# A change to a kernel

A Trainium2 kernel in Tile. Each change is traced through the code before it is run; then its result is given, and at the end why.

## The inputs

From the reference program:

~~~python
D_MODEL = 1024
BATCH = 1
SEQ = 128
DEPTH = 1
DEC_BATCH = 1
DEC_SEQ = 1024
PAST_LEN = 128
GRID_W = 64
CHUNK = 128
D_G = 1024
G_HEADS = 8
G_DIM = D_G // G_HEADS
D_RNN = 1024
LRU_HEADS = 16
LRU_DIM = D_RNN // LRU_HEADS
CONV_W = 4
CONV_PAD_L = 2
LRU_C = 8.0
D_FF = 4 * D_MODEL
N_MOD = 6
EPS = 1e-6
SPLITS = [D_G, 2 * D_G, 2 * D_G + D_RNN, 2 * D_G + 2 * D_RNN, 2 * D_G + 2 * D_RNN + D_MODEL]
IN_COLS = 2 * D_G + 2 * D_RNN + 2 * D_MODEL
kernel_name = "hybrid_gmlp_rglru_diffusion_step"
_drawn_inputs = setup_inputs
def setup_inputs(seed: int = 0) -> dict:
    key = jax.random.key(seed)
    ks = jax.random.split(key, 32)
    nrm = lambda k, s, sc: jax.random.normal(k, s, jnp.float32) * sc
    p_lam = jax.random.uniform(ks[20], (DEPTH, 2, D_RNN), jnp.float32, 0.9, 0.999)
    return {
        'x_prompt': nrm(ks[0], (BATCH, SEQ, D_MODEL), 1.0),
        'x_sample': nrm(ks[1], (DEC_BATCH, DEC_SEQ, D_MODEL), 1.0),
        'state_lru': nrm(ks[2], (DEC_BATCH, DEPTH, 2, D_RNN), 0.5),
        'c': nrm(ks[3], (DEC_BATCH, D_MODEL), 1.0),
        'c_ctx': nrm(ks[4], (D_MODEL,), 1.0),
        'w_ada': nrm(ks[5], (DEPTH, D_MODEL, N_MOD * D_MODEL), 0.5 * D_MODEL ** -0.5),
        'b_ada': nrm(ks[6], (DEPTH, N_MOD * D_MODEL), 0.01),
        'g_pre_mix': 1.0 + nrm(ks[7], (DEPTH, D_MODEL), 0.05),
        'g_post_mix': 1.0 + nrm(ks[8], (DEPTH, D_MODEL), 0.05),
        'g_pre_mlp': 1.0 + nrm(ks[9], (DEPTH, D_MODEL), 0.05),
        'g_post_mlp': 1.0 + nrm(ks[10], (DEPTH, D_MODEL), 0.05),
        'w_in': nrm(ks[11], (DEPTH, D_MODEL, IN_COLS), D_MODEL ** -0.5),
        'g_sgu': 1.0 + nrm(ks[12], (DEPTH, D_G), 0.05),
        'w_sp': nrm(ks[13], (DEPTH, G_HEADS, CHUNK, CHUNK), CHUNK ** -0.5),
        'b_sp': 1.0 + nrm(ks[14], (DEPTH, G_HEADS, CHUNK), 0.05),
        'conv_w': nrm(ks[15], (DEPTH, CONV_W, D_RNN), CONV_W ** -0.5),
        'conv_b': nrm(ks[16], (DEPTH, D_RNN), 0.01),
        'w_ra': nrm(ks[17], (DEPTH, 2, LRU_HEADS, LRU_DIM, LRU_DIM), LRU_DIM ** -0.5),
        'b_ra': nrm(ks[18], (DEPTH, 2, D_RNN), 0.1),
        'w_ri': nrm(ks[19], (DEPTH, 2, LRU_HEADS, LRU_DIM, LRU_DIM), LRU_DIM ** -0.5),
        'b_ri': nrm(ks[21], (DEPTH, 2, D_RNN), 0.1),
        'lam': jnp.log(p_lam) - jnp.log1p(-p_lam),
        'w_br_g': nrm(ks[22], (DEPTH, D_G, D_MODEL), D_G ** -0.5),
        'w_br_r': nrm(ks[23], (DEPTH, D_RNN, D_MODEL), D_RNN ** -0.5),
        'w_out': nrm(ks[24], (DEPTH, D_MODEL, D_MODEL), D_MODEL ** -0.5),
        'w_ff1': nrm(ks[25], (DEPTH, D_MODEL, D_FF), D_MODEL ** -0.5),
        'w_ff2': nrm(ks[26], (DEPTH, D_FF, D_MODEL), D_FF ** -0.5),
    }
def setup_inputs(seed=0):
    import zlib
    import numpy as np
    out = dict(_drawn_inputs(seed))
    spreads = {}
    factors = {'state_lru': 7.429,
     'g_post_mix': 4.33,
     'g_pre_mlp': 3.628,
     'g_post_mlp': 4.108,
     'g_sgu': 7.947,
     'b_sp': 8.0,
     'b_ra': 2.868}
    for name, (base, spread) in spreads.items():
        noise = np.random.default_rng([zlib.crc32(name.encode()), seed]).standard_normal(out[name].shape)
        drawn = base * np.exp(spread * noise) if base else spread * noise
        out[name] = __import__('jax').numpy.asarray(drawn.astype(out[name].dtype))
    for name, factor in factors.items():
        out[name] = (out[name] * factor).astype(out[name].dtype)
    return out
~~~

## The kernel

This version passes the check below. Parts that the changes do not touch are left out, as marked.

~~~python
from contextlib import ExitStack
import concourse.bass as bass
import concourse.tile as tile
from concourse import mybir
from concourse._compat import with_exitstack
from concourse.bass_isa import ReduceOp
F32 = mybir.dt.float32
F32R = mybir.dt.float32r
AF = mybir.ActivationFunctionType
ALU = mybir.AluOpType
PSUM = bass.MemoryType.PSUM
P = 128
D = 1024
KT = D // P
NS = 1024
NP = 128
NT = NS + NP
NTT = NT // P
CW = 384
NC3 = NT // CW
SLOTS = 48
V_CW, V_CB, V_BG, V_LAM, V_H0 = 0, 32, 40, 72, 88
V_GPM, V_GSG, V_C, V_GPL, V_BADA = 104, 112, 120, 136, 144
NV = 192
@with_exitstack
def tile_layer(ctx: ExitStack, tc: tile.TileContext, x, vec, rows, bsp, w_spT, ident_in, w_ada1, w_ada, w_in, w_gate,
               w_br_g, w_br_r, w_out, w_ff1, w_ff2, y_p, y_s, st_out):
    nc = tc.nc
    pe, act, dve, pool, sp = nc.tensor, nc.scalar, nc.vector, nc.gpsimd, nc.sync
    ctx.enter_context(tc.manual_schedule())
    cp = ctx.enter_context(tc.tile_pool(name="cp", bufs=1))
    up = ctx.enter_context(tc.tile_pool(name="up", bufs=SLOTS))
    cnt = [0]
    def U(name, dt=F32, shape=(P, NT)):
        cnt[0] += 1
        return up.tile(list(shape), dt, tag="u", name=f"{name}_{cnt[0]}")
    def C(name, shape, dt=F32):
        return cp.tile(list(shape), dt, tag=name, name=name)
    def f32(t):
        return t.bitcast(F32)
    def split(src, name, shape=(P, NT), eng=None):
        hi, lo = U(name + "h", F32R, shape), U(name + "l", F32R, shape)
        act.activation(hi, src, AF.Copy)
        (eng or dve).tensor_tensor(lo, src, f32(hi), op=ALU.subtract)
        return hi, lo
    def chunks(ap):
        return ap.rearrange("p (c n) -> p c n", c=NC3)
    d_mr = [tc.dram_tile([P, NT], F32, name=f"d_mr{j}") for j in range(KT)]
    d_yr = [tc.dram_tile([P, NT], F32, name=f"d_yr{j}") for j in range(KT - 1)]
    d_x1 = [tc.dram_tile([P, D], F32, name=f"d_xa{t}") for t in range(NTT)]
    d_mod = [[tc.dram_tile([1, D], F32, name=f"d_mod{m}{v}") for v in range(2)] for m in range(4)]
    V = C("V", [P, NV])
    ident = C("ident", [P, P])
    sp.dma_start(V, vec)
    sp.dma_start(ident, ident_in)
    expo = C("expo", [P, 16])
    pool.memset(expo, -0.5)
    sil = C("sil", [P, KT, 2])
    tmp16 = C("tmp16", [P, KT, 2])
    cv = V[:, V_C:V_C + 16].rearrange("p (v k) -> p k v", v=2)
    act.activation(tmp16, cv, AF.Tanh, scale=0.5)
    dve.scalar_tensor_tensor(sil, tmp16, 1.0, cv, op0=ALU.add, op1=ALU.mult)
    dve.tensor_scalar(sil, sil, 0.5, None, op0=ALU.mult)
    def rsqrt_mean(dst, ss, eps):
        pool.tensor_scalar(ss, ss, 1.0 / D, eps, op0=ALU.mult, op1=ALU.add)
        pool.tensor_tensor(dst, ss, expo[:, :dst.shape[-1]], op=ALU.pow)
    w_in_cols = {"u": 0, "xr": 16, "gr": 24, "ga": 32, "gb": 40}
    stream = []
    for j in range(KT):
        stream += [("xr", j), ("gr", j)]
    stream += [("gb", 0), ("gb", 1), ("gb", 2), ("gb", 3), ("gb", 4)]
    for j in range(KT):
        stream += [("br", j)] + ([("gb", j + 5)] if j + 5 < KT else [])
    stream += [("ga", j) for j in range(KT)]
    stream += [("u", j) for j in range(KT)]
    stream += [("bg", j) for j in range(KT)]
    stream += [("f1", j) for j in range(32)]
    def wsrc(kind, j):
        if kind in w_in_cols:
            return w_in[w_in_cols[kind] + j]
        return {"br": w_br_r, "bg": w_br_g, "f1": w_ff1}[kind][j]
    wraw, wconv, wopen = {}, {}, {}
    wpos = [0]
    def w_load(i):
        if i < len(stream) and i not in wraw:
            t = U("wr", F32, (P, D))
            sp.dma_start(t, wsrc(*stream[i]))
            wraw[i] = t
    def w_hi(i, eng=None):
        if i < len(stream) and i not in wconv:
            w_load(i)
            raw = wraw.pop(i)
            wraw[i] = None
            hi, lo = U("wh", F32R, (P, D)), U("wl", F32R, (P, D))
            if eng is None:
                act.activation(hi, raw, AF.Copy)
            else:
                eng.tensor_copy(hi, raw)
            wconv[i] = (hi, lo)
            wopen[i] = raw
    def w_lo(i, eng=None):
        if i in wopen:
            hi, lo = wconv[i]
            (eng or dve).tensor_tensor(lo, wopen.pop(i), f32(hi), op=ALU.subtract)
    def w_convert(i):
        w_hi(i)
        w_lo(i)
    def w_next(kind, j, ahead=True, load=True):
        i = wpos[0]
        assert stream[i] == (kind, j), (stream[i], kind, j)
        w_convert(i)
        wpos[0] += 1
        if load:
            w_load(i + 1)
            w_load(i + 2)
        if ahead:
            w_convert(i + 1)
        return wconv.pop(i)
    def kmm(ps, W, X, k, passes, cs=range(NC3)):
        for p in passes:
            w, v = ((W[0], 0), (W[0], 1), (W[1], 0))[p]
            for c in cs:
                pe.matmul(ps(c), w[:, k * P:(k + 1) * P], X[k][v](c), start=k == 0 and p == 0, stop=k == KT - 1 and p == 2)
    def colmm(ps, W, X, cs=range(NC3), ks=range(KT), between=None, at=()):
        n = 0
        for k in ks:
            for p in range(3):
                kmm(ps, W, X, k, (p,), cs)
                n += NC3
                if between is not None and n in at:
                    next(between)
    def acc(t):
        return lambda c: t[:, c * CW:(c + 1) * CW]
    A1B1 = C("A1B1", [P, 16, 2])
    B1, A1 = A1B1[:, 0:8, :], A1B1[:, 8:16, :]
    ss0, r0 = C("ss0", [P, 16]), C("r0", [P, 16])
    xT = [U("xT") for k in range(KT)]
    silp = U("silp", F32, (P, KT, P))
    pool.memset(silp, 0.0)
    dve.tensor_copy(silp[:, :, 0:2], sil)
    sils = U("sils", F32R, (P, KT, P))
# ... lines 142 to 145 left out
    for t in range(NTT):
        xt.append(U("x", F32, (P, D)))
        sp.dma_start(xt[t], x[t * P:(t + 1) * P, :])
    def ada1_load(g):
        for k in range(KT):
            wa[g, k] = U("wa", F32, (P, D))
            sp.dma_start(wa[g, k], w_ada1[g, k])
    ada1_load(0)
    def ada1_split(g, k, eng=None):
        return split(wa.pop((g, k)), "wa", (P, D), eng)
    def ada1_whole(k, pm):
        w = wa.pop((0, k))
        for q in range(2):
            pe.matmul(pm[q], silp[:, k, :], w[:, q * 512:(q + 1) * 512], start=k == 0, stop=False)
    def ada1(k, pm, w):
        for q in range(2):
            for i in range(2):
                pe.matmul(pm[q], sils[:, k, :], w[i][:, q * 512:(q + 1) * 512], start=k == 0 and i == 0,
                          stop=k == KT - 1 and i == 1)
    def ada1_rows(pm):
        mrow = U("mrow", F32, (4, 2, 512))
        dve.tensor_copy(mrow[:, 0, :], pm[0][:4, :])
        act.activation(mrow[:, 1, :], pm[1][:4, :], AF.Copy)
        return mrow
    def ada1_cols(g, mrow, pmt):
        for i in range(8):
            pe.transpose(pmt[:, i * 4:i * 4 + 4], mrow[:, i // 4, i % 4 * P:(i % 4 + 1) * P], ident[:4, :4])
        o = A1B1.rearrange("p (m g k) v -> p m g k v", m=2, g=2)[:, :, g]
        pt = pmt[:, :32].rearrange("p (m k w v) -> p m k w v", m=2, k=4, w=2)
        bias = V[:, V_BADA:V_BADA + 16].rearrange("p (m g k) -> p m g k", m=2, g=2)[:, :, g]
        dve.tensor_tensor(o, pt[:, :, :, 0], bias.unsqueeze(3).to_broadcast([P, 2, 4, 2]), op=ALU.add)
        dve.tensor_tensor(o, o, pt[:, :, :, 1], op=ALU.add)
        gain = V[:, V_GPM + g * 4:V_GPM + g * 4 + 4].unsqueeze(2).to_broadcast([P, 4, 2])
        dve.scalar_tensor_tensor(o[:, 1], o[:, 1], 1.0, gain, op0=ALU.add, op1=ALU.mult)
# ... lines 180 to 182 left out
    def small():
        lam = V[:, V_LAM:V_LAM + 16]
        act.activation(e1, lam, AF.Abs)
        act.activation(e1, e1, AF.Exp, scale=-1.0)
        dve.tensor_scalar(s1, e1, 2.0, None, op0=ALU.add)
        dve.reciprocal(s1, s1)
# ... lines 189 to 201 left out
    pq = pqs.enter_context(tc.tile_pool(name="pq", bufs=2, space=PSUM, reuse_waits="tile"))
    def P1(name):
        cnt[0] += 1
        return pq.tile([P, 512], F32, tag="p1", name=f"{name}_{cnt[0]}")
    pm1 = [P1("pm") for q in range(2)]
    def warm_up(n):
        for i in range(n):
            pe.matmul(pm1[0], sils[:, 0, :], sils[:, :4, :].rearrange("p k n -> p (k n)"), start=True, stop=True)
    with tc.tile_pool(name="p0", bufs=2, space=PSUM, reuse_waits="tile") as p0:
# ... lines 211 to 214 left out
        def x_norm(t):
            act.activation(junk[:, :D], xt[t], AF.Square, accum_out=ss0[:, t:t + 1])
            rsqrt_mean(r0[:, t:t + 1], ss0[:, t:t + 1], 1e-6)
        def x_scale(t):
            dve.tensor_scalar(xt[t], xt[t], r0[:, t:t + 1], None, op0=ALU.mult)
        pts = {}
        def x_transpose(c, ks):
            for k in ks:
                pts[c, k] = p0.tile([P, CW], F32, tag="pt", name=f"pt{c}_{k}", bufs=4)
                for t in range(3):
                    pe.transpose(pts[c, k][:, t * P:(t + 1) * P], xt[3 * c + t][:, k * P:(k + 1) * P], ident)
        def x_evict(c, ks):
            for k in ks:
                o, pt = xT[k][:, c * CW:(c + 1) * CW], pts.pop((c, k))
                if k % 3 == 1:
                    act.activation(o, pt, AF.Copy)
                else:
                    dve.tensor_copy(o, pt)
        pm = [p0.tile([P, 512], F32, tag="pm", name=f"pm{q}", bufs=2) for q in range(2)]
# ... lines 234 to 267 left out
        pmt = p0.tile([P, CW], F32, tag="pt", name="pmt", bufs=4)
        ada1_cols(0, mrow, pmt)
        warm_up(9)
    with tc.tile_pool(name="pa", bufs=2, space=PSUM, reuse_waits="tile") as pa:
        bank3 = [0]
        def P3(name):
            cnt[0] += 1
            bank3[0] ^= 1
            return pa.tile([P, NC3, 512], F32, tag=f"p3{bank3[0]}", name=f"{name}_{cnt[0]}", bufs=1)
        def pc(t):
            return lambda c: t[:, c, :CW]
        hT, X = [], []
        def modulate(k):
            h, hi, lo = xT[k], U("hh", F32R), U("hl", F32R)
            for v, s in ((0, slice(0, NS)), (1, slice(NS, NT))):
                A, B = A1[:, k, v:v + 1], B1[:, k, v:v + 1]
                for c in (slice(0, CW), slice(CW, NS)) if (k, v) == (0, 0) else (s,):
                    act.activation(hi[:, c], h[:, c], AF.Identity, scale=A, bias=B)
                dve.tensor_scalar(h[:, s], h[:, s], A, B, op0=ALU.mult, op1=ALU.add)
            dve.tensor_tensor(lo, h, f32(hi), op=ALU.subtract)
            xT[k] = None
            hT.append((hi, lo))
            X.append((acc(hi), acc(lo)))
        W0, W1 = w_next("xr", 0, ahead=False, load=False), w_next("gr", 0, ahead=False, load=False)
        px, pg = P3("xr"), P3("gr")
        def ada1_step(ks):
            for k in ks:
                ada1(k, pm1, ada1_split(1, k, pool if k % 2 else None))
        both = ((px, W0), (pg, W1))
        modulate(0)
        modulate(1)
        def k_both(k):
            for passes in ((0, 2), (1,)):
                for ps, W in both:
                    kmm(pc(ps), W, X, k, passes)
# ... lines 303 to 305 left out
        modulate(2)
        colmm(pc(px), W0, X, ks=(2,))
        ada1_step((4, 5))
        modulate(3)
# ... lines 310 to 315 left out
        modulate(4)
        colmm(pc(px), W0, X, ks=(3,))
        colmm(pc(pg), W1, X, ks=(3,))
        k_both(4)
        del mrow, silp, sils, pm
        for k in range(5, KT):
            modulate(k)
            colmm(pc(px), W0, X, ks=(k,))
            colmm(pc(pg), W1, X, ks=(k,))
        del W0, W1
        w_convert(2)
        def gate_hi(j):
            raw = U("gwr", F32, (P, 512))
            sp.dma_start(raw, w_gate[j])
            w = U("gw", F32R, (P, 1024))
            pool.tensor_copy(w[:, :512], raw)
            return raw, w
        def gate_lo(raw, w):
            dve.tensor_tensor(w[:, 512:], raw, f32(w[:, :512]), op=ALU.subtract)
            return w
        def col_matmul(kind, j, between=None, at=(), ahead=False):
            W = w_next(kind, j, ahead=ahead)
            ps = P3(kind)
            colmm(pc(ps), W, X, between=between, at=at)
            return ps
        def xr_evict(ps):
            xr = U("xr")
            act.activation(chunks(xr), ps[:, :, :CW], AF.Copy)
            return xr
        def conv(j, xr):
            xc = U("xc")
            w = lambda k: V[:, V_CW + k * 8 + j:V_CW + k * 8 + j + 1]
            dve.tensor_scalar(xc, xr, w(2), V[:, V_CB + j:V_CB + j + 1], op0=ALU.mult, op1=ALU.add)
            for s, e in ((0, NS), (NS, NT)):
                for k, d in ((0, -2), (1, -1), (3, 1)):
                    a, b = max(s, s - d), min(e, e - d)
                    dve.scalar_tensor_tensor(xc[:, a:b], xr[:, a + d:b + d], w(k), xc[:, a:b], op0=ALU.mult, op1=ALU.add)
            return xc
        def gates(j, gw, xs):
            th = []
            def steps():
                for d in range(2):
                    th.extend([U("th"), U("th")])
                    for h in range(2):
                        ps = P3("g")
                        bank3[0] ^= 1
                        i = d * 2 + h
                        for w in range(2):
                            for c in range(NC3):
                                pe.matmul(ps[:, c, :CW], gw[:, w * 512 + i * P:w * 512 + (i + 1) * P], acc(xs[h])(c),
                                          start=w == 0, stop=w == 1)
                        col = (d * KT + j) * 2 + h
                        o = slice(h * 64, h * 64 + 64)
                        for g in range(2):
                            q = slice(g * 64, g * 64 + 64)
                            act.activation(chunks(th[2 * d + (g ^ h)][o, :]), ps[q, :, :CW], AF.Tanh, scale=0.5,
                                           bias=hbg[q, col:col + 1])
                        yield
            return th, steps()
        def head_hi(xc, xs, h):
            o = slice(h * 64, h * 64 + 64)
            act.activation(xs[h][o, :], xc[o, :], AF.Copy)
        def head_lo(xc, xs):
            for h in range(2):
                o, r = slice(h * 64, h * 64 + 64), slice(64 - h * 64, 128 - h * 64)
                dve.tensor_tensor(xs[h][r, :], xc[o, :], f32(xs[h][o, :]), op=ALU.subtract)
        def decay_tanh(j, th, d):
            tp = U("tp")
            c = slice(d * 8 + j, d * 8 + j + 1)
            act.activation(tp, th[2 * d], AF.Tanh, scale=sp2[:, c], bias=sp2[:, c])
            return tp
        def decay_exp(j, th, d):
            c = slice(d * 8 + j, d * 8 + j + 1)
            act.activation(th[2 * d], th[2 * d], AF.Exp, scale=sp4n[:, c], bias=sp4n[:, c])
        def decay(th, tps):
            for d in range(2):
                a = th[2 * d]
                dve.scalar_tensor_tensor(a, a, 1.0, tps[d], op0=ALU.add, op1=ALU.mult)
                dve.tensor_scalar(a, a, -1.0, 1.0, op0=ALU.mult, op1=ALU.add)
        def norm_act(tps):
            ms = [U("m") for d in range(2)]
            for d in range(2):
                act.activation(ms[d], tps[d], AF.Sqrt, scale=0.25)
            return ms
        def scan(j, d, xc, th, m):
            a, thi = th[2 * d], th[2 * d + 1]
            dve.scalar_tensor_tensor(m, m, 2.5e-7, xc, op0=ALU.max, op1=ALU.mult)
            dve.scalar_tensor_tensor(m, thi, 1.0, m, op0=ALU.add, op1=ALU.mult)
            dve.scalar_tensor_tensor(m, a, 1.0, m, op0=ALU.add, op1=ALU.mult)
            for s, e in ((0, NS), (NS, NT)):
                init = V[:, V_H0 + d * 8 + j:V_H0 + d * 8 + j + 1] if s == 0 else 0.0
                o, aa, bb = thi[:, s:e], a[:, s:e], m[:, s:e]
                if d:
                    o, aa, bb = o[:, ::-1], aa[:, ::-1], bb[:, ::-1]
                dve.tensor_tensor_scan(o, aa, bb, init, op0=ALU.mult, op1=ALU.add)
            last = NS if d else NT - 1
            pool.tensor_copy(states[:, d * 8 + j:d * 8 + j + 1], thi[:, last:last + 1])
        def finish(j, th, eng):
            h = th[1]
            eng.tensor_tensor(h, h, th[3], op=ALU.add)
            y = U("yr")
            eng.tensor_tensor(y, h, gg.pop(j), op=ALU.mult)
            if j + 1 < KT:
                pool.dma_start(d_yr[j], y)
            else:
                yr[j] = y
        def gelu(ps):
            gg = U("gg")
            act.activation(chunks(gg), ps[:, :, :CW], AF.Gelu_apprx_tanh)
            return gg
        def gb_tanh(ps):
            t = U("tb")
            act.activation(chunks(t), ps[:, :, :CW], AF.Tanh, scale=0.5)
            return t
        yr, yrs = {}, []
        warm = C("warm", [P, 1])
        pool.memset(warm, 0.0)
        gg, xcs, tb = {}, {}, {}
        def yr_load(js):
            for j in js:
                yr[j] = U("yrl")
                sp.dma_start(yr[j], d_yr[j])
        def yr_split(js):
            for j in js:
                yrs.append(split(yr.pop(j), "yr"))
        raw, gw = gate_hi(0)
        w_hi(3)
        w_lo(3)
        small()
        gate_lo(raw, gw)
        xr = xr_evict(px)
        gg[0] = gelu(pg)
        del px, pg
        xc = conv(0, xr)
        xs = [U("xs", F32R), U("xs", F32R)]
        for h in range(2):
            head_hi(xc, xs, h)
        head_lo(xc, xs)
        pgr = prev = steps = late = None
        def inner(steps, j, th, tps, nxt):
            next(steps)
            if nxt:
                head_hi(*nxt, 0)
            yield
            next(steps)
            if nxt:
                head_hi(*nxt, 1)
            yield
            for s in steps:
                yield
        for j in range(KT + 1):
            more = j + 1 < KT
            kx, kg = ((("xr", j + 1), ("gr", j + 1)) if more else (("gb", 2 * (j + 1 - KT)), ("gb", 2 * (j + 1 - KT) + 1)))
            if pgr and j < KT:
                gg[j] = gelu(pgr)
            px = col_matmul(*kx, between=steps, at=(12, 30))
            if prev:
                xcp, thp, tps = prev
                for d in range(2):
                    tps.append(decay_tanh(j - 1, thp, d))
                for d in range(2):
                    decay_exp(j - 1, thp, d)
            if more:
                xr = xr_evict(px)
                xcn = conv(j + 1, xr)
                nxt = xcn, [U("xs", F32R), U("xs", F32R)]
            else:
                tb[kx[1]] = gb_tanh(px)
                nxt = None
            if prev:
                ms, tpp = norm_act(tps), tps
            act.activation(warm, warm, AF.Gelu_apprx_tanh)
            if j < KT:
                th, steps = gates(j, gw, xs)
                steps = inner(steps, j, th, [], nxt)
                del xs
            else:
                steps = None
            del px
            pgr = col_matmul(*kg, between=steps, at=(30, 54))
            i = wpos[0]
            w_hi(i, pool)
            w_lo(i)
            w_hi(i + 1, pool)
            if more:
                raw, gw = gate_hi(j + 1)
            if late:
                finish(*late)
                late = None
            if prev:
                decay(thp, tpp)
                scan(j - 1, 0, xcp, thp, ms[0])
                del tpp
            w_lo(i + 1)
            if more:
                gate_lo(raw, gw)
                del raw
                head_lo(*nxt)
            if prev:
                scan(j - 1, 1, xcp, thp, ms[1])
                late = j - 1, thp, pool if j < KT else dve
                del xcp, thp, ms
            if j == KT - 1:
                yr_load(range(3))
                tb[1] = gb_tanh(pgr)
                yr_split(range(3))
            if j < KT:
                prev = xc, th, []
                del th
            if more:
                xc, xs = nxt
            del nxt
        yr_load(range(3, KT - 1))
        tb[3] = gb_tanh(pgr)
        finish(*late)
        del xc, prev, pgr, xr, gw, xcn, steps, late, tps
        yr_split(range(3, KT - 1))
        tb[4] = gb_tanh(col_matmul("gb", 4))
        yr_split((KT - 1,))
        pst = P1("pst")
        pe.transpose(pst[:16, :P], states, ident)
        sto = C("sto", [16, P])
        act.activation(sto, pst[:16, :P], AF.Copy)
        sp.dma_start(st_out, sto)
        rowt = {}
        def ada_load(m, k):
            raw = U("wa", F32, (P, D))
            sp.dma_start(raw, w_ada[k * P:(k + 1) * P, (2 + m) * D:(3 + m) * D])
            return raw
        ada_ready = {}
        ada_sums, ada_rows = [], []
        def ada_row():
            for m, v, t in ada_rows:
                sp.dma_start(d_mod[m][v], t[0:1, :])
            ada_rows.clear()
            if ada_sums:
                m, v, t = ada_sums.pop(0)
                o = U("adr", F32, (P, D))
                pool.partition_all_reduce(o, t, P, ReduceOp.add)
                ada_rows.append((m, v, o))
        def ada_steps():
            raws = [ada_load(0, k) for k in range(2)]
            yield
            for i in range(16):
                m = i // 4
                if i % 4 == 0:
                    a = [U("ada", F32, (P, D)) for v in range(2)]
                for k, raw in enumerate(raws):
                    for v in range(2):
                        sc = sil[:, i % 4 * 2 + k, v:v + 1]
                        if i % 4 == 0 and k == 0:
                            dve.tensor_scalar(a[v], raw, sc, None, op0=ALU.mult)
                        else:
                            dve.scalar_tensor_tensor(a[v], raw, sc, a[v], op0=ALU.mult, op1=ALU.add)
                raws, raw = None, None
# ... lines 571 to 575 left out
                yield
        ada = ada_steps()
        next(ada)
        wv = {}
        def wv_load(h, k):
            raw = U("wvr", F32, (P, 512))
            sp.dma_start(raw, w_in[48 + h * 4 + k // 2, :, (k % 2) * 512:(k % 2 + 1) * 512])
            w = U("wv", F32R, (P, 1024))
            act.activation(w[:, :512], raw, AF.Copy)
            dve.tensor_tensor(w[:, 512:], raw, f32(w[:, :512]), op=ALU.subtract)
            wv[h, k] = w
        Y = [(acc(h), acc(l)) for h, l in yrs]
        for j in range(KT):
            W = w_next("br", j)
            ps = P3("br")
            colmm(pc(ps), W, Y)
            mr = U("mr")
            dve.scalar_tensor_tensor(chunks(mr), chunks(tb.pop(j)), 1.0, ps[:, :, :CW], op0=ALU.add, op1=ALU.mult)
            sp.dma_start(d_mr[j], mr)
            ada_row()
            next(ada)
            if j + 5 < KT:
                tb[j + 5] = gb_tanh(col_matmul("gb", j + 5, ahead=True))
                ada_row()
                next(ada)
        del Y, yrs, mr
        tha = []
        def ga_matmul(j):
            W = w_next("ga", j)
            ps = P3("ga")
            colmm(pc(ps), W, X)
            t = U("ta")
            act.activation(chunks(t), ps[:, :, :CW], AF.Tanh, scale=0.5)
            tha.append(t)
        ga_matmul(0)
        ada_row()
        next(ada)
        for k in range(4):
            wv_load(0, k)
        ga_matmul(1)
        for k in range(4, KT):
            wv_load(0, k)
        ada_row()
        next(ada)
        vt = []
        ssv, rv = C("ssv", [P, KT, NTT]), C("rv", [P, 16])
        for h in range(2):
            vt += [U("v", F32, (P, NTT, P)) for g in range(4)]
            for t in range(NTT):
                if h == 0 and t < KT:
                    wv_load(1, t)
                ps = P1("pv")
                for k in range(KT):
                    xh, xl = hT[k][0][:, t * P:(t + 1) * P], hT[k][1][:, t * P:(t + 1) * P]
                    pe.matmul(ps, xh, wv[h, k][:, :512], start=k == 0, stop=False)
                    pe.matmul(ps, xh, wv[h, k][:, 512:], start=False, stop=False)
                    pe.matmul(ps, xl, wv[h, k][:, :512], start=False, stop=k == KT - 1)
                for g in range(4):
                    act.activation(vt[h * 4 + g][:, t, :], ps[:, g * P:(g + 1) * P], AF.Gelu_apprx_tanh)
            for g in range(h * 4, h * 4 + 4):
                jk = U("jk", F32, (P, NTT, P))
                act.activation(jk, vt[g], AF.Square)
                dve.reduce_sum(ssv[:, g, :], jk, axis=mybir.AxisListType.X)
        wv.clear()
        ssum = C("ssum", [P, NTT])
        wsp = U("wsp", F32, (P, KT, P))
        sp.dma_start(wsp, w_spT)
        bspt = U("bsp", F32, (P, KT, P))
        sp.dma_start(bspt, bsp.to_broadcast([P, KT * P]).rearrange("p (g q) -> p g q", g=KT))
        for j in range(2, KT):
            ga_matmul(j)
            ada_row()
            next(ada, None)
            if j == 2:
                dve.reduce_sum(ssum, ssv.rearrange("p g t -> p t g"), axis=mybir.AxisListType.X)
                rsqrt_mean(rv[:, :NTT], ssum, 1e-6)
            for g in ((0, 1, 2) if j == 2 else (j,)):
                dve.tensor_tensor(vt[g], vt[g], rv[:, :NTT].unsqueeze(2).to_broadcast([P, NTT, P]), op=ALU.mult)
        yg, ygs = [], []
        def yg_split(gs):
            for g in gs:
                ygs.append(split(yg[g], "yg"))
                yg[g] = None
        for g in range(KT):
            pss = P3("s")
            for n in range(NTT):
                pe.matmul(pss[:, n // 3, (n % 3) * P:(n % 3 + 1) * P], vt[g][:, n, :], wsp[:, g, :], start=True, stop=True)
            vt[g] = None
            s = U("s")
            act.activation(chunks(s), pss[:, :, :CW], AF.Copy, scale=V[:, V_GSG + g:V_GSG + g + 1])
            s3 = s.rearrange("p (n q) -> p n q", n=NTT)
            dve.tensor_tensor(s3, s3, bspt[:, g:g + 1, :].to_broadcast([P, NTT, P]), op=ALU.add)
            W = w_next("u", g)
# ... lines 669 to 672 left out
            gu = U("gu")
            act.activation(chunks(gu), ps[:, :, :CW], AF.Gelu_apprx_tanh)
            dve.tensor_tensor(s, s, gu, op=ALU.mult)
            yg.append(s)
            del s, s3, gu
        del wsp, bspt, X, hT
        yg_split(range(4, KT))
        Y = [(acc(h), acc(l)) for h, l in ygs]
        GRP = ((0, 3), (3, 6), (6, 8))
        def KC(name):
            return [[[U(name + "h", F32R, (P, 3, CW)), U(name + "l", F32R, (P, 3, CW))] for c in range(NC3)] for g in range(3)]
        def kc(T, k, c, w):
            return T[k // 3][c][w][:, k % 3, :]
        wo = {}
        def wo_load(h, k):
            raw = U("wor", F32, (P, 512))
            sp.dma_start(raw, w_out[k * P:(k + 1) * P, h * 512:(h + 1) * 512])
            w = U("wo", F32R, (P, 1024))
            act.activation(w[:, :512], raw, AF.Copy)
            dve.tensor_tensor(w[:, 512:], raw, f32(w[:, :512]), op=ALU.subtract)
            wo[h, k] = w
        mg = [None] * 3
        mrl = {0: None}
        def mr_load(j):
            mrl[j] = U("mrl")
            sp.dma_start(mrl[j], d_mr[j])
        mr_load(0)
        for j in range(KT):
            last = j == KT - 1
            W = w_next("bg", j, ahead=not last, load=not last)
            if j >= KT - 3:
                for k in ((0, 1), (2, 3), (4, 5, 6, 7))[j - KT + 3]:
                    wo_load(0, k)
            if j + 1 < KT:
                mr_load(j + 1)
            ps = P3("bg")
            colmm(pc(ps), W, Y)
            t = tha[j]
            tha[j] = None
            dve.scalar_tensor_tensor(chunks(t), chunks(t), 1.0, ps[:, :, :CW], op0=ALU.add, op1=ALU.mult)
            dve.tensor_tensor(t, t, mrl.pop(j), op=ALU.add)
            if j % 3 == 0:
                mg[j // 3] = [[U("mgh", F32R, (P, 3, CW)), U("mgl", F32R, (P, 3, CW))] for c in range(NC3)]
            for c in range(NC3):
                act.activation(kc(mg, j, c, 0), acc(t)(c), AF.Copy)
                dve.tensor_tensor(kc(mg, j, c, 1), acc(t)(c), f32(kc(mg, j, c, 0)), op=ALU.subtract)
        del Y, ygs, t
    pqs.close()
    with tc.tile_pool(name="pb", bufs=8, space=PSUM, reuse_waits="tile") as pb:
        def P1(name):
            cnt[0] += 1
            return pb.tile([P, 512], F32, tag="p1", name=f"{name}_{cnt[0]}")
# ... lines 725 to 727 left out
        for v in range(2):
            for m in (1, 2):
                sp.dma_start(AB2[:, (m - 1) * 2 + v, :], d_mod[m][v].rearrange("o (k p) -> p (o k)", p=P))
        def grow(m, v):
            t, b, g = (U("grow", F32, (P, D)) for i in range(3))
            i = 0 if m == 0 else 1
            sp.dma_start(t, d_mod[m][v].to_broadcast([P, D]))
            sp.dma_start(b, rows[i:i + 1, :].to_broadcast([P, D]))
            sp.dma_start(g, rows[i + 2:i + 3, :].to_broadcast([P, D]))
            dve.tensor_tensor(t, t, b, op=ALU.add)
            dve.tensor_tensor(t, t, g, op=ALU.mult)
            return t
        sse, rse = C("sse", [P, 2 * NTT, 2]), C("rse", [P, 2 * NTT])
        h2 = [[None] * NC3 for _ in range(3)]
        def x_load(t):
            xx = U("xe", F32, (P, D))
            sp.dma_start(xx, x[t * P:(t + 1) * P, :])
            return xx
        xe = {0: x_load(0), 1: x_load(1)}
        def finish_e(t, xn):
            c, o = t // 3, (t % 3) * P
            v = 1 if t == NTT - 1 else 0
            if t % 3 == 0:
                for g in range(3):
                    h2[g][c] = [U("h2h", F32R, (P, 3, CW)), U("h2l", F32R, (P, 3, CW))]
            hf = U("h2f", F32, (P, KT, P))
            for g, (k0, k1) in enumerate(GRP):
# ... lines 755 to 757 left out
                for k in range(k0, k1):
                    act.activation(hf[:, k, :], ps[:, (k - k0) * P:(k - k0 + 1) * P], AF.Identity,
                                   scale=A2[v][:, k:k + 1], bias=B2[v][:, k:k + 1])
                dst = [h2[g][c][w][:, :k1 - k0, o:o + P] for w in range(2)]
                act.activation(dst[0], hf[:, k0:k1, :], AF.Copy)
                dve.tensor_tensor(dst[1], hf[:, k0:k1, :], f32(dst[0]), op=ALU.subtract)
        PRE = 2
        X2 = [((lambda c, k=k: kc(h2, k, c, 0)), (lambda c, k=k: kc(h2, k, c, 1))) for k in range(KT)]
        def pf(ps):
            return lambda c: ps[c][:, :CW]
        pend = None
        for t in range(NTT):
# ... lines 770 to 784 left out
            for h in range(2):
# ... lines 786 to 791 left out
                act.activation(jk[:, h * 512:(h + 1) * 512], ps[h], AF.Square, accum_out=sse[:, t, h:h + 1])
                if t == NTT - 1 and h == 0:
                    del w
                    for k in range(KT):
                        del wo[0, k]
                    for i in range(PRE):
                        w_convert(wpos[0] + i)
            if t % 3 == 2:
                for g in range(3):
                    mg[g][c] = None
            if t == NTT - 1:
                wo.clear()
                del w
            G = G1p if t == NTT - 1 else G1
            dve.tensor_tensor(sse[:, t, 0:1], sse[:, t, 0:1], sse[:, t, 1:2], op=ALU.add)
            rsqrt_mean(rse[:, t:t + 1], sse[:, t, 0:1], 4e-6)
            xx = xe.pop(t)
            for h in range(2):
                s = slice(h * 512, (h + 1) * 512)
                dve.scalar_tensor_tensor(jk[:, s], ps[h], rse[:, t:t + 1], G[:, s], op0=ALU.mult, op1=ALU.mult)
            dve.tensor_tensor(xx, xx, jk, op=ALU.add)
            sp.dma_start(d_x1[t], xx)
            if pend is not None:
                finish_e(*pend)
            act.activation(jk, xx, AF.Square, accum_out=sse[:, NTT + t, 0:1])
            rsqrt_mean(rse[:, NTT + t:NTT + t + 1], sse[:, NTT + t, 0:1], 1e-6)
            xn = U("xn", F32, (P, D))
            act.activation(xn, xx, AF.Copy, scale=rse[:, NTT + t:NTT + t + 1])
            pend = (t, xn)
            del xx, jk
        del G1, G1p, G
        pre = []
        for i in range(PRE):
            W = w_next("f1", i, ahead=False)
            ps = [P1("pf") for c in range(NC3)]
            if i == PRE - 1:
                colmm(pf(ps), W, X2, cs=(0,))
                w_convert(wpos[0])
                finish_e(*pend)
                colmm(pf(ps), W, X2, cs=(1,))
            else:
                colmm(pf(ps), W, X2, cs=range(2))
            pre.append((W, ps))
        del pend, xn
        for W, ps in pre:
            colmm(pf(ps), W, X2, cs=(2,))
        pre = [ps for W, ps in pre]
        del W
        NH = 32
        accs = [None] * NTT
        ssf, rf, ssl = C("ssf", [P, NTT]), C("rf", [P, NTT]), C("ssl", [P, 2])
        def ff1(i):
            if i < PRE:
                ps = pre[i]
            else:
                W = w_next("f1", i)
                ps = [P1("pf") for c in range(NC3)]
                colmm(pf(ps), W, X2)
            f = U("f")
            for c in range(NC3):
                act.activation(f[:, c * CW:(c + 1) * CW], ps[c][:, :CW], AF.Relu)
            dve.tensor_tensor(f, f, f, op=ALU.mult)
            return split(f, "f")
        def w2_load(i):
            raw = U("w2r", F32, (P, D))
            sp.dma_start(raw, w_ff2[i * P:(i + 1) * P, :])
            hi, lo = U("w2h", F32R, (P, D)), U("w2l", F32R, (P, D))
            act.activation(hi, raw, AF.Copy)
            dve.tensor_tensor(lo, raw, f32(hi), op=ALU.subtract)
            return hi, lo
        x1l = {}
        def x1_load(t):
            x1l[t] = U("xl", F32, (P, D))
            sp.dma_start(x1l[t], d_x1[t])
        def norm_sum(t):
            a, u = accs[t], U("ag", F32, (P, D))
            jk = U("jk", F32, (P, D))
            act.activation(jk, a, AF.Square, accum_out=ssf[:, t:t + 1])
            rsqrt_mean(rf[:, t:t + 1], ssf[:, t:t + 1], 1e-6)
            dve.tensor_tensor(u, a, G2p if t == NTT - 1 else G2, op=ALU.mult)
            accs[t] = u
        def norm_out(t):
            u, xl = accs[t], x1l.pop(t)
            if t + 3 < NTT:
                x1_load(t + 3)
            dve.scalar_tensor_tensor(xl, u, rf[:, t:t + 1], xl, op0=ALU.mult, op1=ALU.add)
            sp.dma_start(y_p if t == NTT - 1 else y_s[t * P:(t + 1) * P, :], xl)
        def norm_last(t):
            a, xl, jk, u = accs[t], x1l.pop(t), U("jk", F32, (P, D)), U("ag", F32, (P, D))
            def half(h):
                s = slice(h * 512, (h + 1) * 512)
                act.activation(jk[:, s], a[:, s], AF.Square, accum_out=ssl[:, h:h + 1])
                dve.tensor_tensor(u[:, s], a[:, s], G2p[:, s], op=ALU.mult)
            def out():
                pool.tensor_tensor(ssf[:, t:t + 1], ssl[:, 0:1], ssl[:, 1:2], op=ALU.add)
                rsqrt_mean(rf[:, t:t + 1], ssf[:, t:t + 1], 1e-6)
                for h in range(2):
                    s = slice(h * 512, (h + 1) * 512)
                    dve.scalar_tensor_tensor(xl[:, s], u[:, s], rf[:, t:t + 1], xl[:, s], op0=ALU.mult, op1=ALU.add)
                    sp.dma_start(y_p[:, s], xl[:, s])
# ... lines 892 to 924 left out
        def ff2_mm(ps, f, w, t, h, start, stop):
            fh, fl = (v[:, t * P:(t + 1) * P] for v in f)
            wh, wl = (v[:, h * 512:(h + 1) * 512] for v in w)
            pe.matmul(ps, fh, wh, start=start, stop=False)
            pe.matmul(ps, fh, wl, start=False, stop=False)
            pe.matmul(ps, fl, wh, start=False, stop=stop)
        groups = [(2 * i, 2 * i + 1) for i in range(14)] + [tuple(range(28, 32))]
        prev = None
# ... lines 933 to 948 left out
def kernel(**inputs):
# ... lines 950 to 952 left out
    I = {k: np.asarray(v) for k, v in inputs.items()}
    def ch(a):
        return a.reshape(-1, KT, P).transpose(2, 0, 1).reshape(P, -1)
    def cols(w):
        k, n = w.shape
        return w.reshape(k // P, P, n // P, P).transpose(2, 1, 0, 3).reshape(n // P, P, k)
    br, bi = I["b_ra"][0].reshape(2, KT, 2, 64), I["b_ri"][0].reshape(2, KT, 2, 64)
# ... lines 960 to 967 left out
    wv = w_in[:, D:2 * D].reshape(KT // 2, 2, P, 2, 512).transpose(3, 0, 2, 1, 4).reshape(KT, P, D)
# ... lines 969 to 992 left out
    args = [nc.dram_tensor(k, a.shape, mybir.dt.from_np(a.dtype), kind="ExternalInput").ap() for k, a in arrays.items()]
    outs = (("y_p", (NP, D)), ("y_s", (NS, D)), ("st_out", (16, P)))
    args += [nc.dram_tensor(n, s, F32, kind="ExternalOutput").ap() for n, s in outs]
# ... lines 996 to 1000 left out
~~~

## The check

Each version is built for the chip and then run in the instruction-level simulator with its race detector on. The run must end, and the outputs must be finite and agree with the reference within bounds. A version can fail by a data race, a semaphore race, a deadlock, NaN or inf, wrong values, a read of memory that it has not written, or a refusal by the build. The simulator fills memory that was never written with NaN and refuses most reads of bytes that still belong to an earlier tile. Tile gives a tile its slot at its first write; tiles of one tag take their slots in the order in which the code first writes them, while other ready work may be reordered; a deadlock over slots is found when the kernel is built. The race detector takes semaphore waits and drains, with what follows from them, as order. Queue order serves between TensorE's matmuls and transposes, except in the row-tile case below; on another engine it does not order a compute instruction's write after an earlier compute instruction's read, whatever the distance. It also counts as data races, when nothing orders them, two engines on one PSUM bank and 32-partition quadrant, reads included; two matmuls from different row tiles of one tiling mode into one bank and quadrant; and two Pool instructions in which different Q7 cores both read or both write the same 16 partitions, the cores being counted from each operand's start partition. A wait on an engine's compute instruction covers its earlier compute instructions. Most reads of SBUF or PSUM bytes last written under another tensor's name are refused, padding included.

## Change 1, to the kernel above

~~~diff
--- before.py
+++ after.py
@@ -47,6 +47,7 @@
         return ap.rearrange("p (c n) -> p c n", c=NC3)
     d_mr = [tc.dram_tile([P, NT], F32, name=f"d_mr{j}") for j in range(KT)]
     d_yr = [tc.dram_tile([P, NT], F32, name=f"d_yr{j}") for j in range(KT - 1)]
+    d_tb = [tc.dram_tile([P, NT], F32, name=f"d_tb{j}") for j in range(KT)]
     d_x1 = [tc.dram_tile([P, D], F32, name=f"d_xa{t}") for t in range(NTT)]
     d_mod = [[tc.dram_tile([1, D], F32, name=f"d_mod{m}{v}") for v in range(2)] for m in range(4)]
     V = C("V", [P, NV])
@@ -67,11 +68,10 @@
     w_in_cols = {"u": 0, "xr": 16, "gr": 24, "ga": 32, "gb": 40}
     stream = []
     for j in range(KT):
-        stream += [("xr", j), ("gr", j)]
-    stream += [("gb", 0), ("gb", 1), ("gb", 2), ("gb", 3), ("gb", 4)]
-    for j in range(KT):
-        stream += [("br", j)] + ([("gb", j + 5)] if j + 5 < KT else [])
-    stream += [("ga", j) for j in range(KT)]
+        stream += [("xr", j), ("gr", j)] + ([("gb", j - 1)] if j else [])
+    stream += [("gb", KT - 1)] + [("ga", j) for j in range(4)]
+    stream += [("br", j) for j in range(KT)]
+    stream += [("ga", j) for j in range(4, KT)]
     stream += [("u", j) for j in range(KT)]
     stream += [("bg", j) for j in range(KT)]
     stream += [("f1", j) for j in range(32)]
@@ -410,27 +410,30 @@
                 dve.tensor_tensor_scan(o, aa, bb, init, op0=ALU.mult, op1=ALU.add)
             last = NS if d else NT - 1
             pool.tensor_copy(states[:, d * 8 + j:d * 8 + j + 1], thi[:, last:last + 1])
-        def finish(j, th, eng):
+        def finish(j, th):
             h = th[1]
-            eng.tensor_tensor(h, h, th[3], op=ALU.add)
+            dve.tensor_tensor(h, h, th[3], op=ALU.add)
             y = U("yr")
-            eng.tensor_tensor(y, h, gg.pop(j), op=ALU.mult)
+            dve.tensor_tensor(y, h, gg.pop(j), op=ALU.mult)
             if j + 1 < KT:
-                pool.dma_start(d_yr[j], y)
+                sp.dma_start(d_yr[j], y)
             else:
                 yr[j] = y
         def gelu(ps):
             gg = U("gg")
             act.activation(chunks(gg), ps[:, :, :CW], AF.Gelu_apprx_tanh)
             return gg
-        def gb_tanh(ps):
-            t = U("tb")
+        def gate_tanh(ps, name):
+            t = U(name)
             act.activation(chunks(t), ps[:, :, :CW], AF.Tanh, scale=0.5)
             return t
+        def gb_tanh(j, ps):
+            sp.dma_start(d_tb[j], gate_tanh(ps, "tb"))
+        tha = []
         yr, yrs = {}, []
         warm = C("warm", [P, 1])
         pool.memset(warm, 0.0)
-        gg, xcs, tb = {}, {}, {}
+        gg, xcs = {}, {}
         def yr_load(js):
             for j in js:
                 yr[j] = U("yrl")
@@ -465,9 +468,7 @@
                 yield
         for j in range(KT + 1):
             more = j + 1 < KT
-            kx, kg = ((("xr", j + 1), ("gr", j + 1)) if more else (("gb", 2 * (j + 1 - KT)), ("gb", 2 * (j + 1 - KT) + 1)))
-            if pgr and j < KT:
-                gg[j] = gelu(pgr)
+            kx, kg = (("xr", j + 1), ("gr", j + 1)) if more else (("gb", j), ("ga", 0)) if j < KT else (("ga", 1), ("ga", 2))
             px = col_matmul(*kx, between=steps, at=(12, 30))
             if prev:
                 xcp, thp, tps = prev
@@ -478,9 +479,13 @@
             if more:
                 xr = xr_evict(px)
                 xcn = conv(j + 1, xr)
+                del xr
                 nxt = xcn, [U("xs", F32R), U("xs", F32R)]
             else:
-                tb[kx[1]] = gb_tanh(px)
+                if j < KT:
+                    gb_tanh(j, px)
+                else:
+                    tha.append(gate_tanh(px, "ta"))
                 nxt = None
             if prev:
                 ms, tpp = norm_act(tps), tps
@@ -493,12 +498,12 @@
                 steps = None
             del px
             pgr = col_matmul(*kg, between=steps, at=(30, 54))
-            i = wpos[0]
-            w_hi(i, pool)
-            w_lo(i)
-            w_hi(i + 1, pool)
             if more:
-                raw, gw = gate_hi(j + 1)
+                gg[j + 1] = gelu(pgr)
+                w_convert(wpos[0])
+            else:
+                tha.append(gate_tanh(pgr, "ta"))
+            del pgr
             if late:
                 finish(*late)
                 late = None
@@ -506,18 +511,26 @@
                 decay(thp, tpp)
                 scan(j - 1, 0, xcp, thp, ms[0])
                 del tpp
-            w_lo(i + 1)
+            if more:
+                raw, gw = gate_hi(j + 1)
+                pgb = col_matmul("gb", j)
+                gb_tanh(j, pgb)
+                del pgb
+            i = wpos[0]
+            w_hi(i)
+            w_lo(i)
+            w_hi(i + 1)
             if more:
                 gate_lo(raw, gw)
                 del raw
                 head_lo(*nxt)
+            w_lo(i + 1)
             if prev:
                 scan(j - 1, 1, xcp, thp, ms[1])
-                late = j - 1, thp, pool if j < KT else dve
+                late = j - 1, thp
                 del xcp, thp, ms
             if j == KT - 1:
                 yr_load(range(3))
-                tb[1] = gb_tanh(pgr)
                 yr_split(range(3))
             if j < KT:
                 prev = xc, th, []
@@ -526,11 +539,10 @@
                 xc, xs = nxt
             del nxt
         yr_load(range(3, KT - 1))
-        tb[3] = gb_tanh(pgr)
         finish(*late)
-        del xc, prev, pgr, xr, gw, xcn, steps, late, tps
+        del xc, prev, gw, xcn, steps, late, tps
         yr_split(range(3, KT - 1))
-        tb[4] = gb_tanh(col_matmul("gb", 4))
+        tha.append(gate_tanh(col_matmul("ga", 3), "ta"))
         yr_split((KT - 1,))
         pst = P1("pst")
         pe.transpose(pst[:16, :P], states, ident)
@@ -585,38 +597,36 @@
             dve.tensor_tensor(w[:, 512:], raw, f32(w[:, :512]), op=ALU.subtract)
             wv[h, k] = w
         Y = [(acc(h), acc(l)) for h, l in yrs]
+        tbl = {}
+        def tb_load(j):
+            if j < KT:
+                tbl[j] = U("tbl")
+                sp.dma_start(tbl[j], d_tb[j])
+        def ada_step():
+            ada_row()
+            next(ada, None)
+        tb_load(0)
         for j in range(KT):
             W = w_next("br", j)
+            tb_load(j + 1)
             ps = P3("br")
             colmm(pc(ps), W, Y)
             mr = U("mr")
-            dve.scalar_tensor_tensor(chunks(mr), chunks(tb.pop(j)), 1.0, ps[:, :, :CW], op0=ALU.add, op1=ALU.mult)
+            dve.scalar_tensor_tensor(chunks(mr), chunks(tbl.pop(j)), 1.0, ps[:, :, :CW], op0=ALU.add, op1=ALU.mult)
             sp.dma_start(d_mr[j], mr)
-            ada_row()
-            next(ada)
-            if j + 5 < KT:
-                tb[j + 5] = gb_tanh(col_matmul("gb", j + 5, ahead=True))
-                ada_row()
-                next(ada)
+            ada_step()
+            if j % 2 == 0:
+                ada_step()
         del Y, yrs, mr
-        tha = []
         def ga_matmul(j):
             W = w_next("ga", j)
             ps = P3("ga")
             colmm(pc(ps), W, X)
-            t = U("ta")
-            act.activation(chunks(t), ps[:, :, :CW], AF.Tanh, scale=0.5)
-            tha.append(t)
-        ga_matmul(0)
-        ada_row()
-        next(ada)
-        for k in range(4):
+            tha.append(gate_tanh(ps, "ta"))
+        ga_matmul(4)
+        for k in range(KT):
             wv_load(0, k)
-        ga_matmul(1)
-        for k in range(4, KT):
-            wv_load(0, k)
-        ada_row()
-        next(ada)
+        ada_step()
         vt = []
         ssv, rv = C("ssv", [P, KT, NTT]), C("rv", [P, 16])
         for h in range(2):
@@ -624,6 +634,8 @@
             for t in range(NTT):
                 if h == 0 and t < KT:
                     wv_load(1, t)
+                if h == 1 and t in (1, 4, 7):
+                    ada_step()
                 ps = P1("pv")
                 for k in range(KT):
                     xh, xl = hT[k][0][:, t * P:(t + 1) * P], hT[k][1][:, t * P:(t + 1) * P]
@@ -632,24 +644,24 @@
                     pe.matmul(ps, xl, wv[h, k][:, :512], start=False, stop=k == KT - 1)
                 for g in range(4):
                     act.activation(vt[h * 4 + g][:, t, :], ps[:, g * P:(g + 1) * P], AF.Gelu_apprx_tanh)
+            for k in range(KT):
+                del wv[h, k]
             for g in range(h * 4, h * 4 + 4):
                 jk = U("jk", F32, (P, NTT, P))
                 act.activation(jk, vt[g], AF.Square)
                 dve.reduce_sum(ssv[:, g, :], jk, axis=mybir.AxisListType.X)
-        wv.clear()
         ssum = C("ssum", [P, NTT])
         wsp = U("wsp", F32, (P, KT, P))
         sp.dma_start(wsp, w_spT)
         bspt = U("bsp", F32, (P, KT, P))
         sp.dma_start(bspt, bsp.to_broadcast([P, KT * P]).rearrange("p (g q) -> p g q", g=KT))
-        for j in range(2, KT):
+        for j in range(5, KT):
             ga_matmul(j)
-            ada_row()
-            next(ada, None)
-            if j == 2:
+            ada_step()
+            if j == 5:
                 dve.reduce_sum(ssum, ssv.rearrange("p g t -> p t g"), axis=mybir.AxisListType.X)
                 rsqrt_mean(rv[:, :NTT], ssum, 1e-6)
-            for g in ((0, 1, 2) if j == 2 else (j,)):
+            for g in range(3 * (j - 5), min(3 * (j - 4), KT)):
                 dve.tensor_tensor(vt[g], vt[g], rv[:, :NTT].unsqueeze(2).to_broadcast([P, NTT, P]), op=ALU.mult)
         yg, ygs = [], []
         def yg_split(gs):
~~~

### Trace

1. Hunks in order.
 - `d_tb`: eight DRAM tiles [P, NT].
 - `stream`: gb(j-1) follows each xr/gr pair; then gb7, ga0..3, br0..7, ga4..7.
 - `finish`: DVE compute, store on SP.
 - `gate_tanh`, `gb_tanh(j, ps)`: tb goes to DRAM. `tha` is created before the loop.
 - Loop: `kx, kg` change; gelu runs right after gr; a third `col_matmul("gb", j)` is added; weight conversion moves to ScalarE/VectorE.
 - Loop end: ga3 replaces gb4.
 - br loop: `tbl` tiles are read back; 12 ada steps.
 - ga4 only before the v phase; all eight `wv_load(0, k)`; ada steps at h == 1, t in (1, 4, 7).
 - `del wv[h, k]`; last ga loop j = 5..7 with the vt scaling regrouped.

2. Stream against the calls. Trip j=0 takes xr1, gr1, gb0 (indices 2, 3, 4). Trip j=3 takes xr4, gr4, gb3. Trip j=6 takes xr7, gr7, gb6. Trip j=7 takes gb7, ga0. Trip j=8 takes ga1, ga2. Then come ga3, br0..7, ga4, ga5..7, u. Every `assert stream[i] == (kind, j)` holds. After gr1, `w_convert(wpos[0])` converts 4, `w_next` consumes it, and `w_hi(i)`, `w_hi(i + 1)` convert 5 and 6.

3. Names. `xr` is deleted inside trips with `more` and is dropped from the last `del`. `pgr` is deleted each trip and nothing reads it afterwards. `gg[j + 1]` is set for 1..7, `gg[0]` before the loop, and `finish` pops 0..7. `tha` receives ga0, ga1, ga2, ga3 (j=7: ga0; j=8: ga1, ga2), then 4, 5..7, so `tha[j]` in the bg loop matches.

4. PSUM tags. `P3` toggles `bank3`; a gate tile toggles twice, so it uses the tag opposite to the open column tile. With three column tiles a trip, px takes p31, pgr p30 (gates in p31) and pgb p31; the next px takes p30 with gates in p31. Is p31 evicted by then? `gb_tanh(j, pgb)` is written before the next `col_matmul`, and the g1 eviction precedes pgb in ScalarE's order. The three-bank tags never overlap.

5. `d_tb` order. `sp.dma_start(d_tb[j], ...)` precedes `sp.dma_start(tbl[j], d_tb[j])`. The Trainium skill's DMA page says one queue does not order two DMAs, so a completion wait is needed. These are tracked tiles of `tc.dram_tile`, so the wait is generated. All eight are written in full before `tb_load(0)`. `d_yr[6]` is stored in trip 8 and loaded after the loop.

6. Engines. `finish` on VectorE works on SBUF fp32, which is legal. `scalar_tensor_tensor` reads one PSUM operand, `ps`, beside SBUF `tbl`, within the PSUM page's limit of one.

7. Slots of tag "u" (48) in the main loop, trip 3, just after gr: hT 16, gg 4, late th 2, prev xc/th/tps/ms 9, current xc/xs/gw/th 6, next xc/xs 3, weights 4. That is 44. After `finish` and scan 0 the total drops before gb adds its tiles. This fits.

8. Slots in the br loop. hT 16, yrs 16 and ta0..3 4 make 36. At the mr write of j=3: next weight pair 2, raw 1, tbl[3] and tbl[4] 2, mr 1, giving 42. Ada after its step i=4: two accumulators, two raws, one waiting sum, one `adr` row, so 6. The total is 48, an exact fit. During `w_next`, 49 would be counted with the current pair, but br3's matmuls do not need the blocked write and can run, freeing that pair. No cycle here. Lines 571 to 575 of `ada_steps` are left out; the 6 rests on the printed shape: raws are loaded before a yield, and sums carry (m, v, t).

9. Ada state on entering the v phase. The br loop makes 8 + 4 = 12 steps, i=0..11, so the two sums of m=2 are appended at i=11. The step after ga4 runs `ada_row` (one sum becomes an `adr` row) and i=12 (two new accumulators, two new raws). Again 6: a 2, raws 2, sum 1, row 1. The next `ada_step` is at h == 1, t == 1, so none of these is consumed during h == 0.

10. Slots in the v phase, h=0. hT 16, ta0..4 5, vt 4 (first written at t=0), wv[0, 0..7] 8, weights 3 (ga5 pair, ga6 raw), ada 6. That is 42. Each `wv_load(1, t)` keeps one tile and needs a raw beside it.
 - t=0: 42 + 2 = 44.
 - t=4: 46 + 2 = 48.
 - t=5: 47 + 2 = 49. The raw takes slot 48 and `w` has none.
 - t=6 would need 50.

11. Can other work free a slot at t=5? wv[0, k] is read by every t up to 8. `P1` has two buffers, so TensorE can run only pv tiles 5 and 6 before it needs gelu evictions that stand behind the blocked `act.activation(w[:, :512], raw, AF.Copy)` on ScalarE. So wv[0] stays. The ga5 pair is read by matmuls after the whole v phase. The `adr` row's store stands on SP behind later wvr loads, which need slots themselves. The waiting sum is read only by an all-reduce whose output is a later "u" tile. The ta, hT and vt tiles are all read later. Nothing frees.

12. Does the same count let the version before the change through? There ga0 and ga1 are done, so ta is 2, and its ada steps before this point are 11 + 1 + 1 = 13, so the state is also 6. Base 39; at t=7: 39 + 7 + 2 = 48. It fits exactly, which supports the count. The change holds three more ta tiles across h=0 and offsets them with nothing: moving tb to DRAM helps only before this phase.

13. Remaining places. In h=1, wv[0] is gone and vt adds 4, so there is room. Scaling in the last loop covers g 0..2, 3..5, 6..7, all eight. Ada steps: 12 + 1 + 3 + 3 = 19 calls for 16 steps, with rows drained by the tail; `next(ada, None)` tolerates the end.

14. Weighing. Index order, PSUM tags, DRAM round trips and operand rules all close. The open fault is the slot demand of 49 at `wv_load(1, 5)`, with ScalarE waiting for a slot whose release lies behind ScalarE itself. The build should find this cycle before anything runs. The remaining doubt is the unseen body of `ada_steps`: with two fewer tiles held there, the version would fit.

Verdict before the run: it deadlocks (chance of passing: 27 in 100).

### Result

The version deadlocked.

~~~text
DeadlockException: Deadlock detected!
Tile wv_524_4757 (needed by I-4758, InstActivation from kernel.py::596) is waiting for a slot of tag 'u' of pool 'up' (bufs=48); all of that tag's slots are held by ada_457_4243, ada_500_4569, ada_501_4570, adr_499_4567, hh_56_448, hh_58_456, hh_68_531, hh_74_563, hh_84_614, hh_86_657, hh_88_682, hh_90_707, hl_57_449, hl_59_457, hl_69_532, hl_75_564, hl_85_615, hl_87_658, hl_89_683, hl_91_708, ta_341_3282, ta_364_3431, ta_369_3513, ta_390_3645, ta_482_4525, v_504_4581, v_505_4582, v_506_4583, v_507_4584, wa_502_4575, wa_503_4577, wh_479_4448, wl_480_4449, wr_478_4446, wv_484_4529, wv_486_4534, [cut]
Tile pv_531_4828 (needed by I-4829, InstMatmult from kernel.py::642) is waiting for a slot of tag 'p1' of pool 'pq' (bufs=2); all of that tag's slots are held by pv_525_4760, pv_528_4794.
If the tiles on a line above must be live at the same time, raise bufs= for their tag or give some of them another tag.
  line 1008, in kernel: with tile.TileContext(nc) as tc:
~~~

## Trying a fix

Steps 10 and 11 found it: wv_524 is the tile of `wv_load(1, 5)`, refused a 49th slot of tag 'u' (bufs=48; holder list cut). pv_531, refused by 'p1' (bufs=2), follows. The last three loads must wait until wv[0, k] is released.

~~~diff
--- before.py
+++ after.py
@@ -633,5 +633,5 @@
             vt += [U("v", F32, (P, NTT, P)) for g in range(4)]
             for t in range(NTT):
-                if h == 0 and t < KT:
+                if h == 0 and t < 5:
                     wv_load(1, t)
                 if h == 1 and t in (1, 4, 7):
@@ -647,4 +647,7 @@
             for k in range(KT):
                 del wv[h, k]
+            if h == 0:
+                for k in range(5, KT):
+                    wv_load(1, k)
             for g in range(h * 4, h * 4 + 4):
                 jk = U("jk", F32, (P, NTT, P))
~~~

Through t=4 the peak is 42 + 4 + 2 = 48; then 47 stay. The late loads stand behind the last gelu of h=0, so TensorE can finish and release eight wv tiles. In h=1 hT 16, ta 5, vt 8, wv 8, weights 3 and ada 6 make 46, leaving room for a transient row. The jk tiles clear through VectorE. What remains is the unseen body of `ada_steps` and any later race that the build failure hid, which weighs little. Chance of passing: 85 in 100.

The patched version passed the check.

The run confirms that the build and the simulator accept slot order, data and races; the patched version was not run on a chip. The patch cures the fault and moves three `wv_load(1, k)` calls behind the last gelu of h=0 in the code, so their `wv` tiles are first written only after it. "The last three loads must wait" is too strict: freeing three other tiles, such as `ta` tiles, through h=0 would also do. The forecast's worry about `ada_steps` rested on left-out lines.

## Why change 1 failed

The deciding rule comes from the check: a tile takes a free slot of its tag at its first write, and a cycle over slots is found at build. Before the change only `ga_matmul(0)` and `ga_matmul(1)` came first, so two `ta` tiles were live and the last `wv_load(1, t)` fitted exactly.

On a chip. The build stops while the instructions are being ordered, so no program exists and nothing reaches a chip.

The trace in hindsight. The verdict before the run was right, by the right cause. Steps 10 and 11 decided it.

One statement does not hold:
- Step 14, "with two fewer tiles held there, the version would fit": t=7 needs 42 + 7 + 2 = 51, so three fewer are needed.

The ada count of 6 in steps 8 and 9 rested partly on left-out lines of `ada_steps`. The message confirms it for the v phase by name. The br loop's tight count in step 8 is settled as passable, since the build got beyond it. Step 12's 48 for the earlier version recounts correctly, and the passing run of the patched version bears out the room that step 13 saw in h=1.

To carry over. When a reordering makes long-lived tiles earlier than a slot-hungry prefetch loop, recount the shared tag at that loop's last trips. Then check whether the engine that waits for a slot also stands before the work that would release one.
